# A change to a kernel

A Trainium2 kernel in Tile. Each change is traced through the code before it is run; then its result is given, and at the end why.

## The inputs

From the reference program:

~~~python
D_MODEL = 1024
BATCH = 1
SEQ = 512
DEPTH = 1
HEAD_DIM = 64
A_Q_HEADS = 8
A_KV_HEADS = 2
A_WINDOW = 128
B_GROUPS = ((128, 1), (512, 4), (2048, 16))
B_HEADS_PER_GROUP = 8
A_WIDTH = A_Q_HEADS * HEAD_DIM
B_WIDTH = B_HEADS_PER_GROUP * HEAD_DIM
N_BRANCHES = 2
N_BUCKETS = 32
MAX_DISTANCE = 1024
REL_HEADS = A_Q_HEADS + len(B_GROUPS) * B_HEADS_PER_GROUP
PROJ_SIZES = (A_WIDTH, A_KV_HEADS * HEAD_DIM, A_KV_HEADS * HEAD_DIM,
              len(B_GROUPS) * B_WIDTH, len(B_GROUPS) * B_WIDTH, len(B_GROUPS) * B_WIDTH,
              A_WIDTH, B_WIDTH, N_BRANCHES * D_MODEL)
IN_WIDTH = sum(PROJ_SIZES)
EPS = 1e-6
NEG_INF = -1e30
DEPTH_2 = 2
D_MIX = D_MODEL
A_HEADS = 4
A_WIDTH_2 = A_HEADS * HEAD_DIM
A_CHUNK = 128
B_HEADS = 8
B_DK = 64
B_DV = 64
B_WIDTH_2 = B_HEADS * B_DV
B_CONV = 4
B_CHUNK = 64
C_HEADS = 4
C_DK = 32
C_DV = 64
C_KEY = C_HEADS * C_DK
C_WIDTH = C_HEADS * C_DV
C_RANK = 16
C_TAU = 16.0
C_CHUNK = 64
D_FF = 2816
EPS_2 = 1e-5
def setup_inputs(seed=0):
    out = dict(first_inputs(seed))
    for name, value in second_inputs(seed + 1).items():
        if name != "x":
            out[name + "_2"] = value
    return out
def setup_inputs(seed=0):
    import zlib
    import numpy as np
    out = dict(_drawn_inputs(seed))
    spreads = {}
    factors = {'norm_gain': 8.0,
     'q_norm_a': 8.0,
     'k_norm_a': 8.0,
     'q_norm_b': 8.0,
     'k_norm_b': 8.0,
     'sink_a': 8.0,
     'b_merge': 8.0,
     'sgu_ln_g_2': 8.0,
     'sgu_ln_b_2': 58.326,
     'sgu_b_2': 3.52,
     'gdn_norm_g_2': 2.719,
     'gla_gate_up_2': 3.661,
     'gla_gate_b_2': 8.0,
     'gla_norm_g_2': 5.053}
    for name, (base, spread) in spreads.items():
        noise = np.random.default_rng([zlib.crc32(name.encode()), seed]).standard_normal(out[name].shape)
        drawn = base * np.exp(spread * noise) if base else spread * noise
        out[name] = jnp.asarray(drawn.astype(out[name].dtype))
    for name, factor in factors.items():
        out[name] = (out[name] * factor).astype(out[name].dtype)
    return out
~~~

## The kernel

This version passes the check below. Parts that the changes do not touch are left out, as marked.

~~~python
import math
from contextlib import ExitStack
import numpy as np
import concourse.bass as bass
import concourse.tile as tile
from concourse import mybir
from concourse.masks import make_identity
from concourse._compat import with_exitstack
F32 = mybir.dt.float32
F32R = mybir.dt.float32r
BF16 = mybir.dt.bfloat16
AF = mybir.ActivationFunctionType
# ... lines 13 to 16 left out
T = 512
D = 1024
NT = 4
NEG = -1e30
ALPHA = (2.0 * 2) ** 0.25
# ... lines 22 to 36 left out
def _onehot():
    oh = np.zeros((64, 4, 512), np.float32)
    for g, (w, off, stride, lim, mult) in enumerate(BIAS_SPECS):
        for i in range(w + 127):
            rel = (w - 1 - i) + off
            if abs(rel) <= lim and rel % mult == 0:
                oh[int(_t5_bucket(np.array(rel * stride))), g, i] = 1.0
            else:
                oh[32, g, i] = 1.0
    return oh
# ... lines 47 to 79 left out
def build(ctx, tc, A, out, stage="all"):
    nc = tc.nc
    V, S, G, PE = nc.vector, nc.scalar, nc.gpsimd, nc.tensor
    const = ctx.enter_context(tc.tile_pool(name="const", bufs=1))
    xpool = ctx.enter_context(tc.tile_pool(name="xT", bufs=1))
    ident = const.tile([128, 128], F32, name="ident")
    make_identity(nc, ident)
    mhalf = const.tile([128, 64], F32, name="mhalf")
    G.memset(mhalf, -0.5)
    xTh = xpool.tile([128, 8, T], F32R, name="xTh")
    xTl = xpool.tile([128, 8, T], F32R, name="xTl")
    uid = [0]
    def weights(es, nst, nw, side="left"):
        return pool(es, nm("w"), side), nst, nw
    def nm(s):
        uid[0] += 1
        return f"{s}{uid[0]}"
    def pool(es, name, side="left"):
        return es.enter_context(tc.tile_pool(name=name, bufs=1, side=side, reuse_waits="tile"))
# ... lines 99 to 106 stand in the diff
        return B[name].tile([128, 512], F32, tag="bank", name=nm(name))
    def mmbank():
        return bank("mm")
    def mxbank():
        return bank("mx")
    def bcast(t, n, total_shape=None):
        return t.unsqueeze(len(t.shape)).to_broadcast(list(t.shape) + [n])
    def rows(src):
        n = src.shape[-1]
        return bass.AP(tensor=src.tensor, offset=src.offset, ap=[[0, 128], [1, n]])
    def powhalf(o, i, mul, add):
        n = o.shape[-1]
        G.tensor_scalar(out=o, in0=i, scalar1=mul, scalar2=add, op0=ALU.mult, op1=ALU.add)
        G.tensor_tensor(out=o, in0=o, in1=mhalf[:, 0:n], op=ALU.pow)
    def split(hi, lo, src, eng=None):
        S.activation(hi, src, AF.Copy)
        V.tensor_sub(lo, src, hi.bitcast(F32))
    class Piece:
        def __init__(self, src, k0, nk, c0, ncol, w=None):
            wp, nst, nw = w or WP
            self.hk = nk // 2
            self.parts = []
            for h in range(2):
                r = (k0 + h * self.hk) * 128
                st = wp.tile([128, self.hk, ncol], F32, tag="wst", name=nm("wst"), bufs=nst)
                nc.sync.dma_start(st, src[r:r + self.hk * 128, c0:c0 + ncol].rearrange("(k p) c -> p k c", p=128))
                hi = wp.tile([128, self.hk, ncol], F32R, tag="wh", name=nm("wh"), bufs=nw)
                lo = wp.tile([128, self.hk, ncol], F32R, tag="wl", name=nm("wl"), bufs=nw)
                split(hi, lo, st)
                self.parts.append((hi, lo))
        def at(self, k):
            hi, lo = self.parts[k // self.hk]
            return hi[:, k % self.hk, :], lo[:, k % self.hk, :]
    WP = weights(ctx, 2, 4)
    later = []
    def flush():
        todo = later[:]
        later.clear()
        for f in todo:
            f()
    def mm3(o, ah, al, bh, bl, start, stop):
        mm(o, al, bh, start, False)
        mm(o, ah, bl, False, False)
        mm(o, ah, bh, False, stop)
    def ws_block(src, c0, nm_, sink, nk=8, xh=None, xl=None):
        xh = xTh if xh is None else xh
        xl = xTl if xl is None else xl
        for m in range(0, nm_, 2):
            g = min(2, nm_ - m)
            pc = Piece(src, 0, nk, c0 + m * 128, g * 128)
            ps = [mmbank() for _ in range(g)]
            for kh in range(0, nk, pc.hk):
                for j in range(g):
                    for k in range(kh, kh + pc.hk):
                        wh, wl = pc.at(k)
                        mm3(ps[j], wh[:, j * 128:(j + 1) * 128], wl[:, j * 128:(j + 1) * 128],
# ... lines 163 to 166 left out
    def as_pieces(src, c0, ncol, nk=8):
        per = 4 if ncol > 256 else 8
        return [Piece(src, k1, min(per, nk - k1), c0, ncol) for k1 in range(0, nk, per)]
    def as_block(src, c0, ncol, sink, tok, nk=8, xh=None, xl=None, pcs=None):
        xh = xTh if xh is None else xh
        xl = xTl if xl is None else xl
        per = 4 if ncol > 256 else 8
        pcs = pcs or as_pieces(src, c0, ncol, nk)
        hk = pcs[0].hk
        for t0 in range(0, NT, 2):
            ps = [mmbank() for _ in range(2)]
            for kh in range(0, nk, hk):
                for j in range(2):
                    for k in range(kh, kh + hk):
                        wh, wl = pcs[k // per].at(k % per)
                        mm3(ps[j][:, 0:ncol], xh[:, k, tok(t0 + j)], xl[:, k, tok(t0 + j)], wh, wl, k == 0, k == nk - 1)
# ... lines 183 to 185 left out
    def nat(t):
        return slice(t * 128, (t + 1) * 128)
    def perm(t):
        return slice(t, T, 4)
# ... lines 190 to 192 left out
    def half_T(src, t, h):
        ps = mxbank()
        for j in range(4):
            PE.transpose(ps[:, j * 128:(j + 1) * 128], src[:, (4 * h + j) * 128:(4 * h + j + 1) * 128], ident)
        pv = ps.rearrange("p (k c) -> p k c", k=4)
        split(xTh[:, 4 * h:4 * h + 4, nat(t)], xTl[:, 4 * h:4 * h + 4, nat(t)], pv)
    def open_xr(side):
        A["xres"] = ExitStack()
        A["xr"] = pool(A["xres"], nm("xr"), side).tile([128, NT, D], F32, name=nm("xr"))
    def block1(ahead):
# ... lines 203 to 205 left out
        esw = ExitStack()
        banks(esw, mm=3, mx=4, oa=1)
        dp = ctx.enter_context(tc.tile_pool(name="b1d", bufs=1, space=DRAM))
        with tc.tile_pool(name="b1n", bufs=4, side="right", reuse_waits="tile") as np_:
            gb = np_.tile([128, D], F32, tag="gb", name="gb", bufs=1)
            nc.scalar.dma_start(gb, rows(A["norm_gain"][0]))
            for t in range(NT):
# ... lines 213 to 219 left out
                for h in range(2):
                    hc = slice(h * 512, (h + 1) * 512)
                    V.scalar_tensor_tensor(out=hn[:, hc], in0=xt[:, hc], scalar=rs, in1=gb[:, hc], op0=ALU.mult, op1=ALU.mult)
                    half_T(hn, t, h)
        first = as_pieces(w_in, 0, 512)
# ... lines 225 to 237 left out
        with tc.tile_pool(name="b1b", bufs=1, side="right", reuse_waits="tile") as bp:
            oh = bp.tile([64, 4, 512], F32, name="oh")
# ... lines 240 to 250 left out
        with tc.tile_pool(name="b1e", bufs=1, side="right", reuse_waits="tile") as ep:
# ... lines 252 to 263 left out
        qT = ap.tile([128, 4, T], F32, name="qT")
        def headnorm(ps, nh, outs=None):
# ... lines 266 to 278 left out
        def group(g):
# ... lines 280 to 289 left out
            def put_q(t, ps):
                qn = headnorm(ps, 8)
                def post():
                    tp = mxbank()
# ... lines 294 to 298 left out
            def put_k(t, ps):
                qn = headnorm(ps, 8)
                def post():
                    tp = mxbank()
# ... lines 303 to 311 left out
            def put_kva(t, ps):
                kd = ap.tile([128, 2, 2, 64], F32, tag="kd", name=nm("kd"), bufs=2)
                headnorm(ps[:, 0:128], 2, [kd[:, :, j, :] for j in range(2)])
                def post():
                    tp = mxbank()
# ... lines 317 to 349 left out
            nmx, es, ets, oacc = {}, {}, {}, {}
# ... lines 351 to 384 left out
            def chunks(t):
                lo, hi, _ = span(t)
                return (lo // 128, -(-hi // 128)) if g == 0 else (0, nchunk)
            def turn(t, p):
# ... lines 389 to 392 left out
                if nch <= 2:
                    tp = mxbank()
# ... lines 395 to 400 left out
                else:
                    for j in range(2):
                        tp = mxbank()
# ... lines 404 to 408 left out
            def values(t, p):
# ... lines 410 to 413 left out
                for j in range(2):
                    hc = ((2 * p + j) // 4) * 64 if g == 0 else (2 * p + j) * 64
# ... lines 416 to 438 left out
        for br, c0 in (("a", 5376), ("b", 5888)):
# ... lines 440 to 460 left out
        V.tensor_tensor(out=ea, in0=sinkb.unsqueeze(1).to_broadcast([128, 4, 8]), in1=mst[0], op=ALU.subtract)
# ... lines 462 to 466 left out
        mx = cp.tile([128, 4, 8], F32, name="mxall")
# ... lines 468 to 484 left out
        for br in "ab":
            yh[br] = yp.tile([128, 4, T], F32R, name=f"yh{br}")
            yl[br] = yp.tile([128, 4, T], F32R, name=f"yl{br}")
            gt = gates[br].rearrange("p k c -> p (k c)")
            S.activation(gt, gt, AF.Silu)
        def gate(br, groups):
            for p in range(4):
                y = cp.tile([128, T], F32, tag="y", name=nm("y"), bufs=3)
                for i, g in enumerate(groups):
                    cb = mxbank()
                    mm(cb, psel[:, p, :], chl[g][0], True, False)
                    mm(cb, psel[:, p, :], chl[g][1], False, True)
                    if g == 0:
                        V.tensor_mul(y, oT[g][:, p, :], cb)
                    else:
                        o = y if i == 0 else cp.tile([128, T], F32, tag="y2", name=nm("y2"), bufs=3)
# ... lines 501 to 503 left out
                        if i > 0:
                            G.tensor_tensor(out=y, in0=y, in1=o, op=ALU.add)
                G.tensor_tensor(out=y, in0=y, in1=gates[br][:, p, :], op=ALU.mult)
                split(yh[br][:, p, :], yl[br][:, p, :], y)
        gate("a", (0,))
        gate("b", (1, 2, 3))
        es3.close()
        es0.close()
        open_xr("left")
        mp = pool(es3, "b1m")
        mh = mp.tile([128, 8, T], F32R, name="mh")
        ml = mp.tile([128, 8, T], F32R, name="ml")
        sgm = {}
        def merge_gates(mg):
            for b in range(2):
                def sink(m, ps, b=b):
                    i = b * 8 + mg + m
                    s = sgm[i] = yp.tile([128, T], F32, tag="sgm", name=nm("sgm"), bufs=8)
                    S.activation(s, ps, AF.Sigmoid, bias=bm[:, i:i + 1])
                ws_block(w_in, 6400 + b * 1024 + mg * 128, 2, sink)
        def merge(mg):
            def sink_a(m, ps):
                V.tensor_mul(sgm[mg + m], sgm[mg + m], ps)
            def sink_b(m, ps):
                a, b = sgm[mg + m], sgm[8 + mg + m]
                V.tensor_mul(b, b, ps)
                G.tensor_tensor(out=a, in0=a, in1=b, op=ALU.add)
                split(mh[:, mg + m, :], ml[:, mg + m, :], a)
# ... lines 532 to 538 left out
        es2.close()
        xr = A["xr"]
        for t in range(NT):
            nc.scalar.dma_start(xr[:, t, :], A["x"][0, nat(t), :])
        nxt = ahead()
        for h in range(2):
            def sink(t, ps, h=h):
                xs = xr[:, t, h * 512:(h + 1) * 512]
                V.tensor_add(xs, xs, ps)
                def post():
                    half_T(xr[:, t, :], t, h)
                    S.activation(xs, xs, AF.Copy, scale=2 * ALPHA)
                later.append(post)
            as_block(A["w_out"][0], h * 512, 512, sink, nat, xh=mh, xl=ml)
        flush()
        es3.close()
        esw.close()
        return nxt
    def lnorm(t, po, scale, g, b, pl, done):
        xs = A["xr"][:, t, :]
        st = pl.tile([128, 4], F32, tag="lnst", name=nm("lnst"), bufs=2)
        s0, s1, nmu, rs = (st[:, i:i + 1] for i in range(4))
        hs = [slice(h * 512, (h + 1) * 512) for h in range(2)]
        for h in range(2):
# ... lines 563 to 569 stand in the diff
        V.scalar_tensor_tensor(out=xn, in0=xs, scalar=nmu, in1=g, op0=ALU.add, op1=ALU.mult)
        for h in range(2):
            V.scalar_tensor_tensor(out=xs[:, hs[h]], in0=xn[:, hs[h]], scalar=rs, in1=b[:, hs[h]], op0=ALU.mult, op1=ALU.add)
            if done:
                done(t, h)
    def put_out(t, h):
        hc = slice(h * 512, (h + 1) * 512)
        nc.sync.dma_start(out[0, nat(t), hc], A["xr"][:, t, hc])
    def ln_rows(pl, names, l):
        o = []
        for n in names:
            r = pl.tile([128, D], F32, name=nm("lnr"))
            nc.scalar.dma_start(r, rows(A[n][l]))
            o.append(r)
        return o
    def next_tile(t, scale):
        to_T(A["xr"][:, t, :], t)
        S.activation(A["xr"][:, t, :], A["xr"][:, t, :], AF.Copy, scale=scale)
# ... lines 588 to 630 stand in the diff
            p2 = [Piece(w2, 2 * c, 2, 0, 1024, wf if c == 10 else WP) for c in cs]
            if 10 in cs and ahead:
                nxt = ahead(pre)
            nk = 2 * len(cs)
            for t in range(NT):
                pos = []
                for h in range(2):
                    po = mxbank()
                    for k in range(nk):
                        hh, hl = hs[k // 2]
                        wh, wl = p2[k // 2].at(k % 2)
                        mm3(po, hh[:, k % 2, nat(t)], hl[:, k % 2, nat(t)], wh[:, h * 512:(h + 1) * 512],
                            wl[:, h * 512:(h + 1) * 512], k == 0, k == nk - 1)
                    pos.append(po)
                    if 10 not in cs:
                        xs = xr[:, t, h * 512:(h + 1) * 512]
                        V.tensor_add(xs, xs, po)
                if 10 in cs:
                    if t > 0 and ahead:
                        next_tile(t - 1, scale)
                    lnorm(t, lambda h: pos[h], 0.5, g, b, fp, None if ahead else put_out)
        if ahead:
            next_tile(3, scale)
        esf.close()
        if not nxt or nxt[0] is not es:
            es.close()
        return nxt
    def hview(ap_, h):
        return ap_.rearrange("p (h d) -> p h d", h=h)
# ... lines 660 to 666 stand in the diff
        od = dp.tile([T, 2, 256], F32, name=nm("od"))
        xd = dp.tile([T, D], F32, name=nm("xd"))
        yd = dp.tile([T, D], F32, name=nm("yd"))
        for t in range(NT):
            nc.scalar.dma_start(xd[nat(t), :], A["xr"][:, t, :])
        A["xres"].close()
        M = pool(es0, nm("mix"))
        mk = M.tile([128, 2, 128], F32, name=nm("mk"))
        nc.scalar.dma_start(mk, A["c_masks"][:, 4:6])
        suf, mle, eye16 = mk[:, 0], mk[:, 1, 0:64], mk[:, 1, 80:96]
        even, odd, low, high = (mk[:, 1, i:i + 1] for i in range(64, 68))
        def gates_(n):
            return M.tile([128, NT, 8], F32, name=nm(n))
        beta, lg, eg, ekd, beg, gts, egq, ekl, ekh = (gates_(n) for n in ("beta", "lg", "eg", "ekd", "beg", "gts", "egq", "ekl", "ekh"))
        ekd2 = (ekl, ekh)
        esc = ExitStack()
        C = pool(esc, nm("mixc"), "right")
        es1 = ExitStack()
# ... lines 685 to 695 left out
        def put0(t, ps):
            S.activation(msc[:, t, 0:512], ps, AF.Copy)
        def put1(t, ps):
            S.activation(msc[:, t, 512:800], ps, AF.Copy)
        as_block(w, 2560, 512, put0, nat, pcs=pre)
        as_block(w, 3072, 288, put1, nat)
# ... lines 702 to 705 left out
        S.activation(beta, msc[:, :, 0:8], AF.Exp, scale=-1.0)
        V.tensor_scalar(out=beta, in0=beta, scalar1=1.0, scalar2=None, op0=ALU.add)
        V.reciprocal(beta, beta)
        zd = P1.tile([128, NT, 8], F32, name=nm("zd"))
        V.tensor_tensor(out=zd, in0=msc[:, :, 8:16], in1=dtb[:, 0:1, :].to_broadcast([128, NT, 8]), op=ALU.add)
        softplus_neg(flat(lg), flat(zd))
        V.scalar_tensor_tensor(out=flat(lg), in0=flat(zd), scalar=0.0, in1=flat(lg), op0=ALU.max, op1=ALU.add)
        V.scalar_tensor_tensor(out=lg, in0=lg, scalar=-1.0, in1=dtb[:, 1:2, :].to_broadcast([128, NT, 8]),
                               op0=ALU.mult, op1=ALU.mult)
        ps = bank("fl")
        mm(ps[:, 0:32], tri, flat(lg))
        S.activation(flat(eg), ps[:, 0:32], AF.Exp)
        ps = bank("fl")
        mm(ps[:, 0:32], suf, flat(lg))
        S.activation(flat(ekd), ps[:, 0:32], AF.Exp)
        V.tensor_mul(flat(beg), flat(beta), flat(eg))
        G.tensor_scalar(out=flat(egq), in0=flat(eg), scalar1=0.125, scalar2=None, op0=ALU.mult)
        for o, f in ((ekl, low), (ekh, high)):
            G.tensor_scalar(out=flat(o), in0=flat(ekd), scalar1=f, scalar2=None, op0=ALU.mult)
        gtv = gts.rearrange("q t (a p) -> q t a p", a=2)
        for a, cm in enumerate((ch0, ch1)):
            ps = bank("fl")
            mm(ps[:, 0:32], cm, flat(lg))
# ... lines 729 to 740 left out
        for t in range(NT):
            G.memset(qb[:, t], 0.0)
        cq, ck, cv, cr, cg = (msc[:, :, a:b] for a, b in ((16, 144), (144, 272), (272, 528), (528, 784), (784, 800)))
        def g1(n, *shape):
            return P1.tile([128, *shape], F32, name=nm("gl" + n))
        def g2(n, *shape, bufs=2):
            return P1.tile([128, *shape], F32, tag=f"gl{n}", name=nm("gl" + n), bufs=bufs)
        ps = bank("fl")
        for t in range(NT):
            PE.transpose(ps[0:16, nat(t)], cg[:, t], ident)
        glT = P1.tile([16, T], F32, name=nm("glT"))
        S.activation(glT, ps[0:16, :], AF.Copy)
        ps = bank("fl")
        for t in range(NT):
            mm(ps[:, nat(t)], glT[:, nat(t)], gup)
        la, zl = g1("la", NT, 128), g1("zl", NT, 128)
        V.tensor_tensor(out=zl, in0=ps.rearrange("p (t c) -> p t c", t=NT), in1=gbr.unsqueeze(1).to_broadcast([128, NT, 128]),
                        op=ALU.add)
        softplus_neg(flat(la), flat(zl))
        V.scalar_tensor_tensor(out=flat(la), in0=flat(zl), scalar=0.0, in1=flat(la), op0=ALU.min, op1=ALU.subtract)
        eb, ei, es = zl, g1("ei", NT, 128), g1("es", NT, 128)
        gtc = g1("gtc", NT, 2)
        ps = bank("fl")
        mm(ps, tri, flat(la))
        S.activation(flat(eb), ps, AF.Exp, scale=1.0 / 16)
        S.activation(flat(ei), ps, AF.Exp, scale=-1.0 / 16)
        ps = bank("fl")
        mm(ps, suf, flat(la))
        S.activation(flat(es), ps, AF.Exp, scale=1.0 / 16)
        ps = bank("fl")
# ... lines 771 to 773 left out
        V.scalar_tensor_tensor(out=eb, in0=eb, scalar=32 ** -0.5, in1=cq, op0=ALU.mult, op1=ALU.mult)
# ... lines 775 to 791 left out
        for t in range(NT):
            pp = bank("fl").rearrange("p (h c) -> p h c", h=4)
            mm(pp, kiT[:, t], qb[:, t])
            pt = g2("pt", 4, 128)
            V.tensor_tensor(out=pt, in0=pp, in1=tri.unsqueeze(1).to_broadcast([128, 4, 128]), op=ALU.mult)
            pk = bank("fl")
            for a in range(2):
                mm(pk[:, a * 256:(a + 1) * 256], kdm[:, t, a, :], cv[:, t])
# ... lines 800 to 802 left out
            po = bank("fl")
            for h in range(4):
                mm(po[:, h * 64:(h + 1) * 64], pt[:, h, :], cv[:, t, h * 64:(h + 1) * 64])
            for a in range(2):
                if st is not None:
                    mm(po[a * 64:(a + 1) * 64, 256:512], qdT[:, t * 128 + a * 64:t * 128 + a * 64 + 64], st)
                if 2 * t + a < 7:
                    if st is None:
                        st = kv[:, a, :]
                    else:
                        sn = g2("st", 256, bufs=3)
                        V.scalar_tensor_tensor(out=sn, in0=st, scalar=gtc[:, t, a:a + 1], in1=kv[:, a, :],
                                               op0=ALU.mult, op1=ALU.add)
                        st = sn
            S.activation(og[:, t], po[:, 0:256], AF.Copy)
            r0 = 64 if t == 0 else 0
            V.tensor_add(og[r0:128, t], og[r0:128, t], po[r0:128, 256:512])
        S.activation(cr, cr, AF.Silu)
        G.tensor_tensor(out=cr.rearrange("p t (h d) -> p t h d", h=4), in0=cr.rearrange("p t (h d) -> p t h d", h=4),
# ... lines 822 to 825 left out
        V.tensor_reduce(out=ss, in_=hview(sq, 16), axis=AX.X, op=ALU.add)
        powhalf(ss, ss, 1.0 / 64, 1e-5)
        V.tensor_tensor(out=hview(flat(og), 16), in0=hview(flat(og), 16), in1=bcast(ss, 64), op=ALU.mult)
# ... lines 829 to 832 left out
        ps = bank("fl")
        for h in range(4):
            PE.transpose(ps[:, h * 128:(h + 1) * 128], ws[:, h, :], ident)
        V.tensor_tensor(out=ws, in0=ps.rearrange("p (h c) -> p h c", h=4),
                        in1=triu.unsqueeze(1).to_broadcast([128, 4, 128]), op=ALU.mult)
        sb4 = P1.tile([4, 128], F32, name=nm("sb4"))
        nc.scalar.dma_start(sb4, A["sgu_b_2"][l])
        ps = bank("fl")
        PE.transpose(ps[:, 0:4], sb4, ident[0:4, 0:4])
        sbT = P1.tile([128, 4], F32, name=nm("sbT"))
        S.activation(sbT, ps[:, 0:4], AF.Copy)
# ... lines 844 to 847 left out
        def put_a(t, ps):
            S.activation(aa[:, t], ps, AF.Copy)
        as_block(w, 0, 512, put_a, nat)
# ... lines 851 to 859 left out
        for t in range(NT):
            V.scalar_tensor_tensor(out=av[:, t], in0=av[:, t], scalar=mv[:, t, 0:1], in1=lgr[:, 0, :], op0=ALU.subtract, op1=ALU.mult)
            V.scalar_tensor_tensor(out=av[:, t], in0=av[:, t], scalar=rs[:, t:t + 1], in1=lgr[:, 1, :], op0=ALU.mult, op1=ALU.add)
        for h in range(4):
            hc = slice(h * 64, h * 64 + 64)
            pz = bank("fl")[:, 0:256].rearrange("p (t d) -> p t d", t=NT)
            mm(pz, ws[:, h, :], av[:, :, hc])
            V.scalar_tensor_tensor(out=au[:, :, hc], in0=pz, scalar=sbT[:, h:h + 1], in1=au[:, :, hc],
                                   op0=ALU.add, op1=ALU.mult)
        nc.scalar.dma_start(od[:, 0, :].rearrange("(t p) c -> p t c", p=128), au)
        es1.close()
        cw48 = C.tile([48, 128], F32, name=nm("cw48"))
        nc.scalar.dma_start(cw48, A["gdn_conv_w_2"][l].rearrange("k (c p) -> (k c) p", p=128))
        ps = bank("fl")
        PE.transpose(ps[:, 0:48], cw48, ident[0:48, 0:48])
        cw = C.tile([128, 4, 12], F32, name=nm("cw"))
        S.activation(cw.rearrange("p k c -> p (k c)"), ps[:, 0:48], AF.Copy)
        gng2 = M.tile([128, 1], F32, name=nm("gng2"))
        for j in range(2):
            nc.scalar.dma_start(gng2[j * 64:(j + 1) * 64], A["gdn_norm_g_2"][l].unsqueeze(1))
# ... lines 880 to 887 stand in the diff
            S.activation(y, ps, AF.Copy, scale=cw[:, 3, c:c + 1])
            for k in (2, 1, 0):
                d = 3 - k
                V.scalar_tensor_tensor(out=y[:, d:T], in0=ps[:, 0:T - d], scalar=cw[:, k, c:c + 1], in1=y[:, d:T],
                                       op0=ALU.mult, op1=ALU.add)
            S.activation(y, y, AF.Silu)
            def post():
                tp = bank("fl")
                for t in range(NT):
                    PE.transpose(tp[:, nat(t)], y[:, nat(t)], ident)
                tv = tp.rearrange("a (t j d) -> a t j d", t=NT, j=2)
                if kind == 2:
                    vk[p] = C.tile([128, NT, 2, 2, 64], F32, tag="vk", name=nm("vk"), bufs=3)
                    V.tensor_tensor(out=vk[p][:, :, :, 0, :], in0=tv,
                                    in1=beta[:, :, 2 * p:2 * p + 2].unsqueeze(3).to_broadcast([128, NT, 2, 64]), op=ALU.mult)
                    return
                o = C.tile([128, NT, 2, 64], F32, tag="tk", name=nm("tk"), bufs=4)
                S.activation(o, tv, AF.Square)
                ss = C.tile([128, 8], F32, tag="css", name=nm("css"), bufs=2)
                V.tensor_reduce(out=ss, in_=o.rearrange("a t j d -> a (t j) d"), axis=AX.X, op=ALU.add)
# ... lines 908 to 912 left out
        es3 = ExitStack()
        P3 = pool(es3, nm("mixs"))
        es2 = ExitStack()
# ... lines 916 to 919 left out
        for t in range(NT):
            G.memset(mvz[:, t], 0.0)
        ms32s = [P2.tile([128, 8, 128], F32, name=nm("ms32")) for _ in range(2)]
        y32s = [P2.tile([128, 8, 128], F32, name=nm("y32")) for _ in range(2)]
        ssts = [[P3.tile([128, 128], F32, name=nm("sst")) for _ in range(2)] for _ in range(2)]
        us = [P3.tile([128, NT, 128], F32, name=nm("u")) for _ in range(2)]
        for i in range(2):
            for a in (ms32s[i], y32s[i], *ssts[i]):
                G.memset(a, 0.0)
# ... lines 929 to 932 left out
        def t3(n, tag, shape, bufs=2):
            return P3.tile(shape, F32, tag=tag, name=nm(n), bufs=bufs)
        def units(a):
            return a.rearrange("p t j d -> p (t j d)")
        wT, qT, ub, kd, PT = {}, {}, {}, {}, {}
        def heads(p):
            hs = slice(2 * p, 2 * p + 2)
            k, q, ms32, y32 = ktok[p], qtok[p], ms32s[p % 2], y32s[p % 2]
            wT[p], qT[p] = t3("wT", "wT", [128, T]), t3("qT", "qT", [128, T])
            ub[p], kd[p] = t3("ub", "ub", [128, NT, 2, 64]), t3("kd", "kd", [128, NT, 2, 2, 64])
# ... lines 943 to 948 left out
            E = PT[p] = t3("PT", "PT", [128, NT, 2, 64], 4)
            V.tensor_tensor(out=lgm, in0=overhead(mle), in1=perhead(lg), op=ALU.mult)
            ps = bank("gd")
            mm(ps, suf, units(lgm))
            S.activation(units(E), ps, AF.Exp)
            yield 1
# ... lines 955 to 959 left out
            for src in (k, bk, q):
                tp = bank("gd")
                for t in range(NT):
                    PE.transpose(tp[:, nat(t)], src[:, t].rearrange("p j d -> p (j d)"), ident)
                tv = tp.rearrange("a (n c) -> a n c", n=8)
                if src is k:
                    S.activation(kT, tp, AF.Copy)
                elif src is bk:
                    S.activation(zv[0:64, :, 0, 0, :], tv[0:64], AF.Copy)
                    V.tensor_copy(zv[64:128, :, 0, 1, :], tv[64:128])
                else:
                    S.activation(zv[0:64, :, 1, 0, :], tv[0:64], AF.Copy, scale=0.125)
                    V.tensor_scalar(out=zv[64:128, :, 1, 1, :], in0=tv[64:128], scalar1=0.125, scalar2=None, op0=ALU.mult)
                if src is k:
                    yield 1
            mw = sm("mw", 32)
            for t in range(0, NT, 2):
                kq = bank("gd").rearrange("a (t w j c) -> a t w j c", t=2, w=2, j=2)
                for i in range(2):
                    for a in range(2):
                        r = slice(64 * a, 64 * a + 64)
                        mm(kq[r, i].rearrange("a w j c -> a (w j c)"), kT[:, (t + i) * 128 + 64 * a:(t + i) * 128 + 64 * a + 64],
                           mvz[:, t + i, a].rearrange("a w j d -> a (w j d)"))
                us_ = slice(2 * t, 2 * t + 4)
                for qd_ in range(4):
                    r = slice(32 * qd_, 32 * qd_ + 32)
                    c = slice(32 * (qd_ % 2), 32 * (qd_ % 2) + 32)
                    V.tensor_tensor(out=mw[r, us_, :].rearrange("a (t j) c -> a t j c", j=2), in0=kq[r, :, 0, :, c],
                                    in1=E[r, t:t + 2, :, c], op=ALU.mult)
                for qd_ in (0, 2):
                    r = slice(32 * qd_, 32 * qd_ + 32)
                    r2 = slice(32 * qd_ + 32, 32 * qd_ + 64)
# ... lines 992 to 994 left out
            yield 1
            mc = sm("mc", 16)
            V.tensor_scalar(out=mc, in0=mw[:, :, 0:16], scalar1=even, scalar2=None, op0=ALU.mult)
            V.scalar_tensor_tensor(out=mc, in0=mw[:, :, 16:32], scalar=odd, in1=mc, op0=ALU.mult, op1=ALU.add)
            ms16 = sm("ms16", 32)
            G.memset(ms16[:, :, 0:16], 0.0)
            G.tensor_scalar(out=ms16[:, :, 16:32], in0=mw[:, :, 16:32], scalar1=even, scalar2=None, op0=ALU.mult)
            yc = sm("yc", 16)
            G.tensor_copy(yc, eye16.unsqueeze(1).to_broadcast([128, 8, 16]))
            tmp = sm("ytmp", 16)
            vks = vk[p]
            G.tensor_tensor(out=vks[:, :, :, 1, :], in0=k, in1=perhead(beg), op=ALU.mult)
            G.tensor_tensor(out=q, in0=q, in1=perhead(egq), op=ALU.mult)
            for a in range(2):
                G.tensor_tensor(out=kd[p][:, :, a], in0=k, in1=perhead(ekd2[a]), op=ALU.mult)
            for m0 in range(0, 15, 4):
                ms = range(m0, min(15, m0 + 4))
                gps = bank("gd")
                gv = {m: gps[:, (m - m0) * 128:(m - m0 + 1) * 128].rearrange("a (h s) -> a h s", h=8) for m in ms}
                for m in ms:
                    mm(gv[m], gth[:, m, :], mc)
                yield 1
                for m in ms:
# ... lines 1018 to 1021 left out
                    yield 1
# ... lines 1023 to 1027 left out
            pv = bank("gd")[:, 0:256].rearrange("a (h c) -> a h c", h=8)
            for u in range(8):
                for qd_ in range(4):
                    r = slice(32 * qd_, 32 * qd_ + 32)
                    mm(pv[r, u, :], ms16[r, u, :], tw[r, u, :])
            fw = sm("fw", 32)
            S.activation(fw, pv, AF.Copy)
            yield 1
            pv = bank("gd")[:, 0:256].rearrange("a (h c) -> a h c", h=8)
            for u in range(8):
                for qd_ in range(4):
                    r = slice(32 * qd_, 32 * qd_ + 32)
                    mm(pv[r, u, :], fw[r, u, :], yw[r, u, :])
            for qd_ in range(4):
                r = slice(32 * qd_, 32 * qd_ + 32)
                V.tensor_tensor(out=y32[r, :, r], in0=yw[r], in1=pv[r], op=ALU.subtract)
            yield 1
# ... lines 1045 to 1047 left out
            for lhs, rhs, o in ((y32, fs, vs), (ms32, vs, fs), (y32, fs, None)):
                for hh in range(2):
                    pv = bank("gd")
                    for i in range(4):
                        u = hh * 4 + i
                        mm(pv[:, i * 128:(i + 1) * 128], lhs[:, u, :], rhs[:, u].rearrange("a w d -> a (w d)"))
                    h4 = slice(hh * 4, hh * 4 + 4)
                    if o is not None:
                        S.activation(o[:, h4].rearrange("a u w d -> a (u w d)"), pv, AF.Copy)
                    else:
                        pw = pv.rearrange("a (u w d) -> a u w d", u=4, w=2)
                        for wi, dst_ in ((1, wk), (0, ub[p])):
                            V.tensor_tensor(out=dst_[:, 2 * hh:2 * hh + 2].rearrange("a t j d -> a (t j) d"),
                                            in0=vs[:, h4, wi, :], in1=pw[:, :, wi, :], op=ALU.subtract)
                    yield 1
            for src, dst_ in ((wk, wT[p]), (q, qT[p])):
                tp = bank("gd")
                for t in range(NT):
# ... lines 1066 to 1078 stand in the diff
                ps = bank("gd")
                ubt = ub[p][r, t].rearrange("a j d -> a (j d)")
                if n == 0:
                    V.tensor_copy(u[r, t], ubt)
# ... lines 1083 to 1089 stand in the diff
                    for j in range(2):
                        q = slice(64 * j, 64 * j + 64)
                        pq = ps[q, 128 + 64 * j:192 + 64 * j]
                        if n > 0:
                            V.scalar_tensor_tensor(out=sn[q, q], in0=so[q, q], scalar=gtv[q, t, a, p:p + 1], in1=pq,
                                                   op0=ALU.mult, op1=ALU.add)
                        else:
# ... lines 1097 to 1105 stand in the diff
            powhalf(ss, ss, 1.0 / 64, 1e-5)
            V.tensor_tensor(out=o.rearrange("a t j d -> a (t j) d"), in0=po.rearrange("a (u d) -> a u d", d=64),
# ... lines 1108 to 1119 stand in the diff
                for g_ in list(gens):
                    if next(g_, 0) == 0:
                        gens.remove(g_)
                n += 1
                if fill is not None and n % every == 0:
                    next(fill, 0)
                if n % 3 == 2:
                    flush()
            for _ in fill or ():
                pass
            flush()
        def qkvz(kinds, m0, m1):
            for kind in kinds:
                ws_block(w, (512, 1024, 1536, 2048)[kind] + m0 * 128, m1 - m0,
                         lambda m, ps, kind=kind: put_qkv(kind, m0 + m, ps))
        wo = A["w_out_2"][l]
        def wout(ks, pcs, t, h):
            po = mmbank()
            hc = slice(h * 512, (h + 1) * 512)
            for k in ks:
                wh, wl = pcs[k - k % 2].at(k % 2)
                mm3(po, xTh[:, k, nat(t)], xTl[:, k, nat(t)], wh[:, hc], wl[:, hc], k == ks[0], k == ks[-1])
            return po
        def pieces(ks):
            return {k: Piece(wo, k, 2, 0, 1024) for k in ks[::2]}
        def ac():
            for t in range(NT):
                oa = C.tile([128, 4, 128], F32, tag="cy", name=nm("oa"), bufs=3)
                nc.scalar.dma_start(oa.rearrange("p k c -> p (k c)"), od[nat(t)].rearrange("t a c -> t (a c)"))
                ps = mmbank()
                for i in range(4):
                    PE.transpose(ps[:, i * 128:(i + 1) * 128], oa[:, i], ident)
                pv = ps.rearrange("p (k c) -> p k c", k=4)
                for i, k in ((0, 0), (2, 6)):
                    split(xTh[:, k:k + 2, nat(t)], xTl[:, k:k + 2, nat(t)], pv[:, i:i + 2])
                yield 1
            ks = (0, 1, 6, 7)
            pcs = pieces(ks)
# ... lines 1158 to 1166 stand in the diff
        qkvz((1, 0, 2), 2, 4)
        qkvz((3,), 0, 4)
# ... lines 1169 to 1205 stand in the diff
    order = [(f"{n}{l}", l) for l in range(2) for n in "fmg"]
    opens = {"f": lambda l, *a: open_ffn(l, "ffn1", *a), "g": lambda l, *a: open_ffn(l, "ffn2", *a),
             "m": lambda l, *a: as_pieces(A["w_in_2"][l], 2560, 512)}
    runs = {"f": lambda l, *a: ffn(l, "ffn1", "ln1", *a), "g": lambda l, *a: ffn(l, "ffn2", "ln3", *a), "m": mixer}
    def opener(i):
        return lambda *a: opens[order[i][0][0]](order[i][1], *a)
    pre = block1(opener(0))
    for i, (name, l) in enumerate(order):
        if name == stage or i == len(order) - 1:
            runs[name[0]](l, pre)
            break
        pre = runs[name[0]](l, pre, opener(i + 1), ALPHA if order[i + 1][0][0] == "m" else 2 * ALPHA)
    A["xres"].close()
@with_exitstack
def blocks_kernel(ctx: ExitStack, tc: tile.TileContext, args, out):
    build(ctx, tc, args, out)
# ... lines 1222 to 1226 left out
def kernel(**inputs):
# ... lines 1228 to 1231 left out
    for name in _INS + list(CONSTS):
        a = np.ascontiguousarray(CONSTS[name] if name in CONSTS else inputs[name])
        arrays[f"in_{name}_dram"] = a
        args[name] = nc.dram_tensor(f"in_{name}_dram", a.shape, mybir.dt.from_np(a.dtype), kind="ExternalInput").ap()
    out = nc.dram_tensor("out_0_dram", (1, T, D), F32, kind="ExternalOutput").ap()
# ... lines 1237 to 1240 left out
~~~

## The check

Each version is built for the chip and then run in the instruction-level simulator with its race detector on. The run must end, and the outputs must be finite and agree with the reference within bounds. A version can fail by a data race, a semaphore race, a deadlock, NaN or inf, wrong values, a read of memory that it has not written, or a refusal by the build. The simulator fills memory that was never written with NaN and refuses most reads of bytes that still belong to an earlier tile. Tile gives a tile its slot at its first write; tiles of one tag take their slots in the order in which the code first writes them, while other ready work may be reordered; a deadlock over slots is found when the kernel is built.

## Change 1, to the kernel above

~~~diff
--- before.py
+++ after.py
@@ -99,8 +99,9 @@
     def mm(o, a, b, start=True, stop=True):
         PE.matmul(o, a, b, start=start, stop=stop)
     B = {}
-    def banks(es, **n):
-        B.clear()
+    def banks(es, keep=(), **n):
+        for name in [k for k in B if k not in keep]:
+            del B[name]
         for name, bufs in n.items():
             B[name] = es.enter_context(tc.tile_pool(name=nm("ps" + name), bufs=bufs, space=PSUM, reuse_waits="tile"))
     def bank(name):
@@ -563,7 +564,7 @@
             V.tensor_tensor_reduce(out=xs[:, hs[h]], in0=po(h), in1=xs[:, hs[h]], scale=scale, scalar=0.0 if h == 0 else s0,
                                    op0=ALU.add, op1=ALU.add, accum_out=s0 if h == 0 else s1)
         V.tensor_scalar(out=nmu, in0=s1, scalar1=-1.0 / D, scalar2=None, op0=ALU.mult)
-        xn = pl.tile([128, D], F32, tag="lnx", name=nm("lnx"), bufs=2)
+        xn = pl.tile([128, D], F32, tag="lnx", name=nm("lnx"), bufs=1)
         sq = pl.tile([128, D], BF16, tag="lnq", name=nm("lnq"), bufs=1)
         S.activation(sq, xs, AF.Square, bias=nmu, accum_out=rs)
         powhalf(rs, rs, 1.0 / D, 1e-5)
@@ -588,43 +589,49 @@
     def open_ffn(l, f, pre=None):
         es, w = pre[0:2] if pre else (ExitStack(), None)
         w = w or weights(es, 3, 5, "right")
-        return es, w, [Piece(A[f"{f}_{n}_2"][l], 0, 8, 0, 256, wp) for n, wp in (("w1", w), ("w3", WP if pre else w))]
+        return es, w, [Piece(A[f"{f}_{n}_2"][l], 0, 8, 0, 256, wp) for n, wp in (("w1", w), ("w3", WP if pre else w))], []
+    def hidden_tiles(pl, bufs):
+        return tuple(pl.tile([128, 2, T], F32R, tag=n, name=nm(n), bufs=bufs) for n in ("hh", "hl"))
+    def prod(o, pc, j, n0, n1):
+        for k in range(8):
+            wh, wl = pc.at(k)
+            mm3(o, wh[:, j * 128:(j + 1) * 128], wl[:, j * 128:(j + 1) * 128], xTh[:, k, n0:n1],
+                xTl[:, k, n0:n1], k == 0, k == 7)
+    def act(sa, pa, pb, oh, ol):
+        S.activation(sa, pa, AF.Silu)
+        V.tensor_mul(sa, sa, pb)
+        split(oh, ol, sa)
+    def hidden_half(pl, pre, n0, bufs):
+        if not pre[3]:
+            pre[3].extend(hidden_tiles(pl, bufs))
+        hh, hl = pre[3]
+        ab = [mmbank().rearrange("p (j n) -> p j n", j=2) for _ in range(2)]
+        for i in range(2):
+            for j in range(2):
+                prod(ab[i][:, j, :], pre[2][i], j, n0, n0 + 256)
+        sa = pl.tile([128, T], F32, tag="sa", name=nm("sa"), bufs=min(bufs, 2)).rearrange("p (j n) -> p j n", j=2)
+        act(sa, ab[0], ab[1], hh[:, :, n0:n0 + 256], hl[:, :, n0:n0 + 256])
     def ffn(l, f, ln, pre, ahead=None, scale=None):
         w1, w3, w2 = (A[f"{f}_{w}_2"][l] for w in ("w1", "w3", "w2"))
         xr = A["xr"]
-        es, wf, first = pre
+        es, wf = pre[0:2]
         nxt = None
         esf = ExitStack()
         banks(esf, mm=3, mx=5)
         fp = pool(esf, nm("ffn"), "right")
         g, b = ln_rows(fp, (ln + "_g_2", ln + "_b_2"), l)
         def hidden(c):
-            pcs = first if c == 0 else [Piece(w, 0, 8, c * 256, 256, wf) for w in (w1, w3)]
-            hh = fp.tile([128, 2, T], F32R, tag="hh", name=nm("hh"), bufs=3)
-            hl = fp.tile([128, 2, T], F32R, tag="hl", name=nm("hl"), bufs=3)
-            def prod(o, pc, j, n0, n1):
-                for k in range(8):
-                    wh, wl = pc.at(k)
-                    mm3(o, wh[:, j * 128:(j + 1) * 128], wl[:, j * 128:(j + 1) * 128], xTh[:, k, n0:n1],
-                        xTl[:, k, n0:n1], k == 0, k == 7)
-            def act(pa, pb, oh, ol, shape):
-                sa = fp.tile([128, T], F32, tag="sa", name=nm("sa"), bufs=2).rearrange(*shape[0], **shape[1])
-                S.activation(sa, pa, AF.Silu)
-                V.tensor_mul(sa, sa, pb)
-                split(oh, ol, sa)
             if c == 0:
-                for n0 in (0, 256):
-                    ab = [mmbank().rearrange("p (j n) -> p j n", j=2) for _ in range(2)]
-                    for i in range(2):
-                        for j in range(2):
-                            prod(ab[i][:, j, :], pcs[i], j, n0, n0 + 256)
-                    act(ab[0], ab[1], hh[:, :, n0:n0 + 256], hl[:, :, n0:n0 + 256], (("p (j n) -> p j n",), {"j": 2}))
-            else:
-                for j in range(2):
-                    ab = [mmbank() for _ in range(2)]
-                    for i in range(2):
-                        prod(ab[i], pcs[i], j, 0, T)
-                    act(ab[0], ab[1], hh[:, j, :], hl[:, j, :], (("p n -> p n",), {}))
+                for n0 in (256,) if pre[3] else (0, 256):
+                    hidden_half(fp, pre, n0, 3)
+                return pre[3]
+            pcs = [Piece(w, 0, 8, c * 256, 256, wf) for w in (w1, w3)]
+            hh, hl = hidden_tiles(fp, 3)
+            for j in range(2):
+                ab = [mmbank() for _ in range(2)]
+                for i in range(2):
+                    prod(ab[i], pcs[i], j, 0, T)
+                act(fp.tile([128, T], F32, tag="sa", name=nm("sa"), bufs=2), ab[0], ab[1], hh[:, j, :], hl[:, j, :])
             return hh, hl
         for cs in ((0,), (1, 2), (3, 4), (5, 6), (7, 8), (9, 10)):
             hs = [hidden(c) for c in cs]
@@ -660,7 +667,9 @@
     def mixer(l, pre, ahead=None, scale=None):
         w = A["w_in_2"][l]
         esw = ExitStack()
-        banks(esw, mm=3, gd=3, fl=2)
+        esg = ExitStack()
+        banks(esw, mm=3)
+        banks(esg, ("mm",), gd=3, fl=2)
         B["mx"] = B["fl"]
         es0 = ExitStack()
         dp = es0.enter_context(tc.tile_pool(name=nm("mixd"), bufs=1, space=DRAM))
@@ -880,8 +889,9 @@
         qtok, ktok, vk, zs = {}, {}, {}, {}
         def put_qkv(kind, p, ps):
             if kind == 3:
-                zs[p] = M.tile([128, T], F32, name=nm("zs"))
-                S.activation(zs[p], ps, AF.Silu)
+                if p % 2 == 0:
+                    zs[p // 2] = (M if p else C).tile([128, 2, T], F32, name=nm("zs"))
+                S.activation(zs[p // 2][:, p % 2], ps, AF.Silu)
                 return
             c = kind * 4 + p
             y = C.tile([128, T], F32, tag="cy", name=nm("cy"), bufs=3)
@@ -1066,13 +1076,18 @@
                     PE.transpose(tp[:, nat(t)], src[:, t].rearrange("a j d -> a (j d)"), ident)
                 S.activation(dst_, tp, AF.Copy)
                 yield 1
+        pos = {}
         def scan(p):
             sst, u = ssts[p % 2], us[p % 2]
-            po = bank("fl")
             for t in range(NT):
                 G.memset(u[64:128, t], 0.0)
             for n in range(8):
                 t, a = n // 2, n % 2
+                if n % 4 == 0 and p % 2 == 0:
+                    pos[p // 2, n // 4] = bank("fl")
+                po = pos[p // 2, n // 4]
+                c0 = (p % 2) * 256 + (t % 2) * 128
+                first, last = p % 2 == 0 and n % 4 < 2, p % 2 == 1 and n % 4 > 1
                 r = slice(64 * a, 64 * a + 64)
                 tk = slice(64 * n, 64 * n + 64)
                 so, sn = sst[n % 2], sst[(n + 1) % 2]
@@ -1083,7 +1098,7 @@
                 else:
                     mm(ps[r, 0:128], wT[p][:, tk], so)
                     V.tensor_tensor(out=u[r, t], in0=ubt, in1=ps[r, 0:128], op=ALU.subtract)
-                    mm(po[r, nat(t)], qT[p][:, tk], so, n == 1, False)
+                    mm(po[r, c0:c0 + 128], qT[p][:, tk], so, first, False)
                 yield 1
                 if n < 7:
                     mm(ps[:, 128:256], kd[p][:, t, a].rearrange("a j d -> a (j d)"), u[:, t])
@@ -1097,9 +1112,13 @@
                             V.tensor_copy(sn[q, q], pq)
                 for j in range(2):
                     c = slice(64 * j, 64 * j + 64)
-                    mm(po[r, t * 128 + 64 * j:t * 128 + 64 * j + 64], PT[p][r, t, j, :], u[r, t, c], n == 0 and j == 0, n >= 6 and j == 1)
+                    mm(po[r, c0 + 64 * j:c0 + 64 * j + 64], PT[p][r, t, j, :], u[r, t, c], first and n == 0 and j == 0, last and j == 1)
                 yield 1
-            o = t3("o", "o", [128, NT, 2, 64])
+                if n % 4 == 3 and p % 2 == 1:
+                    outputs(p // 2, t // 2)
+        def outputs(b, h):
+            po = pos[b, h]
+            o = t3("o", "o", [128, 4, 2, 64], 1)
             S.activation(units(o), po, AF.Square)
             ss = t3("oss", "oss", [128, 8])
             V.tensor_reduce(out=ss, in_=o.rearrange("a t j d -> a (t j) d"), axis=AX.X, op=ALU.add)
@@ -1108,12 +1127,15 @@
                             in1=bcast(ss, 64), op=ALU.mult)
             def post():
                 tp = bank("fl")
-                for t in range(NT):
-                    PE.transpose(tp[:, nat(t)], o[:, t].rearrange("a j d -> a (j d)"), ident)
-                V.scalar_tensor_tensor(out=zs[p], in0=tp, scalar=gng2, in1=zs[p], op0=ALU.mult, op1=ALU.mult)
-                split(xTh[:, 2 + p, :], xTl[:, 2 + p, :], zs[p])
+                for i in range(4):
+                    PE.transpose(tp[:, nat(i)], o[:, i].rearrange("a j d -> a (j d)"), ident)
+                hc = slice(h * 256, h * 256 + 256)
+                z = zs[b][:, :, hc]
+                V.scalar_tensor_tensor(out=z, in0=tp.rearrange("a (w c) -> a w c", w=2), scalar=gng2, in1=z,
+                                       op0=ALU.mult, op1=ALU.mult)
+                ks = slice(2 + 2 * b, 4 + 2 * b)
+                split(xTh[:, ks, hc], xTl[:, ks, hc], z)
             later.append(post)
-            yield 1
         def weave(*gens, fill=None, every=1):
             gens, n = list(gens), 0
             while gens:
@@ -1158,9 +1180,11 @@
             for t in range(NT):
                 for h in range(2):
                     po = wout(ks, pcs, t, h)
+                    hc = slice(h * 512, (h + 1) * 512)
                     ya = C.tile([128, 512], F32, tag="cy", name=nm("ya"), bufs=3)
-                    S.activation(ya, po, AF.Copy)
-                    nc.scalar.dma_start(yd[nat(t), h * 512:(h + 1) * 512], ya)
+                    nc.scalar.dma_start(ya, xd[nat(t), hc])
+                    V.tensor_add(ya, ya, po)
+                    nc.scalar.dma_start(yd[nat(t), hc], ya)
                     yield 1
         qkvz((1, 0, 2), 0, 2)
         weave(heads(0), heads(1))
@@ -1169,37 +1193,41 @@
         weave(heads(2), heads(3), scan(0), scan(1), fill=ac(), every=3)
         es2.close()
         esc.close()
+        esg.close()
+        banks(esg, ("mm",), gd=2, fl=2, mx=1)
         open_xr("right")
         xr = A["xr"]
         es4 = ExitStack()
         P4 = pool(es4, nm("mixo"))
         for t in range(NT):
-            nc.scalar.dma_start(xr[:, t, :], xd[nat(t), :])
-            ya = P4.tile([128, D], F32, tag="lnx", name=nm("ya"), bufs=2)
-            nc.scalar.dma_start(ya, yd[nat(t), :])
-            G.tensor_tensor(out=xr[:, t, :], in0=xr[:, t, :], in1=ya, op=ALU.add)
+            nc.scalar.dma_start(xr[:, t, :], yd[nat(t), :])
         g, b = ln_rows(P4, ("ln2_g_2", "ln2_b_2"), l)
+        pcs = pieces((2, 3))
         def pairs01():
-            pcs = pieces((2, 3))
-            for t in range(NT):
+            for t in range(2):
                 for h in range(2):
                     po = wout((2, 3), pcs, t, h)
                     xs = xr[:, t, h * 512:(h + 1) * 512]
                     V.tensor_add(xs, xs, po)
                     yield 1
         weave(scan(2), scan(3), fill=pairs01(), every=3)
-        pcs = pieces((4, 5))
+        pcs.update(pieces((4, 5)))
         nxt = ahead() if ahead else None
         for t in range(NT):
-            pos = [wout((4, 5), pcs, t, h) for h in range(2)]
+            po = [wout((4, 5) if t < 2 else (2, 3, 4, 5), pcs, t, h) for h in range(2)]
             if t > 0 and ahead:
                 next_tile(t - 1, scale)
-            lnorm(t, lambda h: pos[h], 1.0, g, b, P4, None if ahead else put_out)
+            lnorm(t, lambda h: po[h], 1.0, g, b, P4, None if ahead else put_out)
+            if t == 2 and ahead:
+                if t == 1:
+                    next_tile(1, scale)
+                hidden_half(pool(nxt[0], nm("hid"), "right"), nxt, 0, 1)
         if ahead:
             next_tile(3, scale)
         es4.close()
         es3.close()
         es0.close()
+        esg.close()
         esw.close()
         return nxt
     A = dict(A)
~~~

### Trace

1. The diff, in order.
   - `banks` takes `keep` and deletes only the other names.
   - `lnx` drops from 2 buffers to 1.
   - `open_ffn` returns a fourth item, a list. `hidden_tiles`, `prod`, `act` and `hidden_half` move out of `ffn`.
   - `hidden(0)` can start from tiles already half filled.
   - `mixer` splits PSUM: `mm=3` on `esw`; `gd=3, fl=2` on `esg`.
   - `zs` becomes two tiles `[128, 2, T]`, the first in `C`, the second in `M`.
   - `scan` puts two pairs in one `fl` bank, one bank per half of the tokens. `outputs(b, h)` does the normalisation; tag `o` has 1 buffer.
   - `ac` folds `xd` into `yd`.
   - `esg` is closed and refilled with `gd=2, fl=2, mx=1`; `pairs01` covers t = 0, 1; the final loop uses four k for t ≥ 2 and calls `hidden_half` at t = 2.

2. PSUM budget and names. First phase: 3 + 3 + 2 = 8 banks. `banks(esg, ("mm",), gd=2, fl=2, mx=1)` follows `esg.close()`: 3 + 2 + 2 + 1 = 8. `keep` retains `B["mm"]`, whose pool is still open in `esw`; the stale alias `B["mx"] = B["fl"]` is deleted and `mx` gets its own pool. Could a postponed `post` hold a closed pool? It calls `bank("fl")` when it runs, and `weave` ends with `flush()`, before `esg.close()`. `ffn` calls `banks(esf, ...)` with empty `keep`, so all names are replaced there.

3. Shared accumulation bank. `first = p % 2 == 0 and n % 4 < 2`.
   - p=0, n=0: no `qT` product; `PT` j=0 writes `po[0:64, 0:64]` with start; j=1 writes columns 64:128 without.
   - p=1, n=0: columns 256:384, rows 0:64, no start.
   - p=0, n=1: `qT` product on rows 64:128 with start; p=1, n=1 follows without.
   - n=2, 3: columns 128:256 and 384:512, no start.
   - n=4, 5 start a second bank likewise, on the `qT` product; n=7 is the last trip.

   Question: do the products without start land on clear bits? By the Trainium skill's PSUM page, a first matmul clears the 2 KiB bank on the quadrants it writes. A start on rows 0:64 therefore clears the p=1 columns there too, and leaves rows 64:128 alone. Each later first write of a column overwrites; subsequent ones add.

4. Does the start of p=0 always precede the products of p=1? `weave` resumes `scan(0)` before `scan(1)` in every round, and both have the same yields, so the start is written first. Tile tracks same-bank pairs within a tensor and keeps two TensorE instructions in queue order. The PSUM page says matmuls start and complete in program order. No other start falls between: p=0 starts only at n%4 of 0 and 1, on different quadrants. On row tiles, both scans' `PT` products at one n use the same rows `r`, and the next n's `PT` writes the other 64 rows of its bank, on different quadrants. Closed, on the order of emission.

5. Is `po` complete when `outputs` reads it? `scan(1)` calls `outputs(0, 0)` after the second yield of n=3. In that round `scan(0)` has already resumed past its own n=3 and begun n=4, which writes `pos[0, 1]`, the other slot. At n=7, `scan(0)` has ended. `t // 2` is 0 for n=3 and 1 for n=7, matching `n // 4`. Complete both times.

6. Slots of `fl` and `o`. Order of first writes: `pos[0,0]`, `pos[0,1]`, `tp`, `tp`. The first `tp` needs `pos[0,0]` released: its last readers are the `Square` and the `tensor_tensor` of `outputs(0,0)`, both earlier in the code and independent of `tp`. For `o` with one buffer, the second write needs the first `post`'s transposes to exist. `outputs(b,0)` and `outputs(b,1)` are 8 rounds apart and `flush()` runs every third round, so the `post` is in place. The G `powhalf` could sit beside a `kd[2]` write waiting for `kd[0]`; that release hangs on scan products only, not on `outputs`. No cycle appears.

7. Layout. Column `(p % 2) * 256 + (t % 2) * 128 + 64j + d` is block i = 2w + t%2 of `o`. Transposing gives features by tokens at `nat(i)`, and `"a (w c) -> a w c"` gives c = 128(t%2) + token. That meets `zs[b][:, w, h*256 + c]`, and `xTh[:, 2+2b:4+2b, hc]` has the same `[128, 2, 256]` shape. `tp` is the only PSUM input of the `scalar_tensor_tensor`. `zs[0]` lives in `C`; its last use is in a `post` flushed before `esc.close()`. `zs[1]` is in `M`, under `es0`.

8. `gd=2` in the last weave: `scan(2)` and `scan(3)` each hold one `ps`. The next n's `ps` needs the previous one of the same scan, whose last readers (`sn` updates) are traced before it. Two are enough. `mx=1`: each `half_T` takes one bank and its `split` frees it. The body of `to_T` is left out.

9. `ac` and `yd`. `ya` is loaded from `xd`, added with `po`, stored: all 4 × 2 blocks, and `for _ in fill` exhausts `ac`. Then `xr` is loaded from `yd`, equal to the old `xd + ya`. `xd` was fully written at the top of `mixer`.

10. Final loop. t < 2: `pairs01` adds k = 2, 3 and the loop k = 4, 5. t ≥ 2: all four. `pcs` has keys 2 and 4 and `pcs[k - k % 2]` finds them. The two pieces hold 4 of the 4 `wh`/`wl` slots of `WP` to the end. Does `ahead()` ask `WP` for more? The mixer is followed by `g`, and `opener` passes no `pre`, so both first pieces use `w`: 4 of 5 slots. No deadlock.

11. `hidden_half` at t == 2 reads `xTh[:, k, 0:256]`. Is tile 1 transposed by then? `next_tile(t - 1, scale)` with t=2 ran just before `lnorm`, and tile 0 at t=1. The inner `if t == 1` is dead code and not needed. The two `mm` banks it takes follow the readers of `po`, with 3 in the pool. `wout` for t=3 reads columns 384:512, untouched until `next_tile(3)`.

12. In `ffn`, `pre[3]` is filled, so only n0 = 256 is computed, into the same `hh`, `hl`; without it both halves run. Columns 256:512 of `xTh` come from `next_tile(2)` and `next_tile(3)`. `hid` is opened on `nxt[0]` above the weights on the right side and closes before them. It stays open through the next `ffn1`, whose list is fresh and empty.

13. Space per partition at the mixer's end: `hid` adds 4096 + 4096 + 2048 = 10240 bytes. Removed: half of `zs` from `M` 4096, one `o` 2048, one `lnx` 4096, together 10240. The sum is unchanged there. In `ffn`: xT 32, WP 40, xr 16, w 52, hid 10, fp about 42, total about 192 KiB plus constants, against about 208. During the first weave `C` grows 4096, `M` shrinks 4096 and `o` shrinks 2048.

14. Weighing: no fault is found. The riskiest access is the p=1 product without start in the bank that p=0 opens; it closes on `first = p % 2 == 0 and n % 4 < 2` together with `weave` resuming p=0 first. What remains is space in parts left out and the order the scheduler keeps on that bank. The forecast is a pass.

Verdict before the run: it passes the check (chance of passing: 82 in 100).

### Result

The version passed the check.

## Why change 1 passed

A near version was refused by the build:

~~~text
ValueError: Not enough space for pool "w1851" with 80 kb per partition, max_allocated=0 in MemoryType.SB. There was 52.8125 kb per partition left
  Pool allocated at kernel.py:98
  line 1266, in kernel: blocks_kernel(tc, args, out)
~~~

From that version to this one:

~~~diff
--- before.py
+++ after.py
@@ -565,5 +565,5 @@
                                    op0=ALU.add, op1=ALU.add, accum_out=s0 if h == 0 else s1)
         V.tensor_scalar(out=nmu, in0=s1, scalar1=-1.0 / D, scalar2=None, op0=ALU.mult)
-        xn = pl.tile([128, D], F32, tag="lnx", name=nm("lnx"), bufs=2)
+        xn = pl.tile([128, D], F32, tag="lnx", name=nm("lnx"), bufs=1)
         sq = pl.tile([128, D], BF16, tag="lnq", name=nm("lnq"), bufs=1)
         S.activation(sq, xs, AF.Square, bias=nmu, accum_out=rs)
@@ -591,6 +591,6 @@
         w = w or weights(es, 3, 5, "right")
         return es, w, [Piece(A[f"{f}_{n}_2"][l], 0, 8, 0, 256, wp) for n, wp in (("w1", w), ("w3", WP if pre else w))], []
-    def hidden_tiles(pre):
-        return tuple(pre[1][0].tile([128, 2, T], F32R, tag=n, name=nm(n), bufs=3) for n in ("hh", "hl"))
+    def hidden_tiles(pl, bufs):
+        return tuple(pl.tile([128, 2, T], F32R, tag=n, name=nm(n), bufs=bufs) for n in ("hh", "hl"))
     def prod(o, pc, j, n0, n1):
         for k in range(8):
@@ -598,12 +598,11 @@
             mm3(o, wh[:, j * 128:(j + 1) * 128], wl[:, j * 128:(j + 1) * 128], xTh[:, k, n0:n1],
                 xTl[:, k, n0:n1], k == 0, k == 7)
-    def act(pre, pa, pb, oh, ol, shape):
-        sa = pre[1][0].tile([128, T], F32, tag="sa", name=nm("sa"), bufs=2).rearrange(*shape[0], **shape[1])
+    def act(sa, pa, pb, oh, ol):
         S.activation(sa, pa, AF.Silu)
         V.tensor_mul(sa, sa, pb)
         split(oh, ol, sa)
-    def hidden_half(pre, n0):
+    def hidden_half(pl, pre, n0, bufs):
         if not pre[3]:
-            pre[3].extend(hidden_tiles(pre))
+            pre[3].extend(hidden_tiles(pl, bufs))
         hh, hl = pre[3]
         ab = [mmbank().rearrange("p (j n) -> p j n", j=2) for _ in range(2)]
@@ -611,5 +610,6 @@
             for j in range(2):
                 prod(ab[i][:, j, :], pre[2][i], j, n0, n0 + 256)
-        act(pre, ab[0], ab[1], hh[:, :, n0:n0 + 256], hl[:, :, n0:n0 + 256], (("p (j n) -> p j n",), {"j": 2}))
+        sa = pl.tile([128, T], F32, tag="sa", name=nm("sa"), bufs=min(bufs, 2)).rearrange("p (j n) -> p j n", j=2)
+        act(sa, ab[0], ab[1], hh[:, :, n0:n0 + 256], hl[:, :, n0:n0 + 256])
     def ffn(l, f, ln, pre, ahead=None, scale=None):
         w1, w3, w2 = (A[f"{f}_{w}_2"][l] for w in ("w1", "w3", "w2"))
@@ -624,13 +624,13 @@
             if c == 0:
                 for n0 in (256,) if pre[3] else (0, 256):
-                    hidden_half(pre, n0)
+                    hidden_half(fp, pre, n0, 3)
                 return pre[3]
             pcs = [Piece(w, 0, 8, c * 256, 256, wf) for w in (w1, w3)]
-            hh, hl = hidden_tiles(pre)
+            hh, hl = hidden_tiles(fp, 3)
             for j in range(2):
                 ab = [mmbank() for _ in range(2)]
                 for i in range(2):
                     prod(ab[i], pcs[i], j, 0, T)
-                act(pre, ab[0], ab[1], hh[:, j, :], hl[:, j, :], (("p n -> p n",), {}))
+                act(fp.tile([128, T], F32, tag="sa", name=nm("sa"), bufs=2), ab[0], ab[1], hh[:, j, :], hl[:, j, :])
             return hh, hl
         for cs in ((0,), (1, 2), (3, 4), (5, 6), (7, 8), (9, 10)):
@@ -891,5 +891,5 @@
             if kind == 3:
                 if p % 2 == 0:
-                    zs[p // 2] = M.tile([128, 2, T], F32, name=nm("zs"))
+                    zs[p // 2] = (M if p else C).tile([128, 2, T], F32, name=nm("zs"))
                 S.activation(zs[p // 2][:, p % 2], ps, AF.Silu)
                 return
@@ -1085,6 +1085,6 @@
                 t, a = n // 2, n % 2
                 if n % 4 == 0 and p % 2 == 0:
-                    pos[p // 2] = bank("fl")
-                po = pos[p // 2]
+                    pos[p // 2, n // 4] = bank("fl")
+                po = pos[p // 2, n // 4]
                 c0 = (p % 2) * 256 + (t % 2) * 128
                 first, last = p % 2 == 0 and n % 4 < 2, p % 2 == 1 and n % 4 > 1
@@ -1118,6 +1118,6 @@
                     outputs(p // 2, t // 2)
         def outputs(b, h):
-            po = pos[b]
-            o = t3("o", "o", [128, 4, 2, 64])
+            po = pos[b, h]
+            o = t3("o", "o", [128, 4, 2, 64], 1)
             S.activation(units(o), po, AF.Square)
             ss = t3("oss", "oss", [128, 8])
@@ -1222,5 +1222,5 @@
                 if t == 1:
                     next_tile(1, scale)
-                hidden_half(nxt, 0)
+                hidden_half(pool(nxt[0], nm("hid"), "right"), nxt, 0, 1)
         if ahead:
             next_tile(3, scale)
~~~

The place that broke in the near version was SBUF space. There, `hidden_tiles` and `act` took `hh`, `hl` and `sa` from `pre[1][0]`, the weights pool. That pool holds 3 + 5 + 5 slots of 4 KiB, 52 KiB; three `hh` and three `hl` of 4 KiB and two `sa` of 2 KiB add 28 KiB. The sum is the message's 80 kb, against 52.8125 kb left. The rule, that a pool must fit what is left, comes from the message.

In this version the weights pool stays at 52 KiB and `hidden_half(pool(nxt[0], nm("hid"), "right"), nxt, 0, 1)` opens 4 + 4 + 2 = 10 KiB. Another 10 KiB is freed: one `lnx` (4), one `o` (2), and `zs[0]` moved from `M` to `C` (4), which `esc.close()` releases. If the refused pool was the one the mixer opens through `ahead()`, which is likely, 62 KiB meets 62.8125.

The near version also kept `pos[p // 2]`. `scan(0)` starts n = 4 before `scan(1)` calls `outputs(0, 0)`, so the new bank would have been read. The refusal came first, so this was not run; the key `pos[p // 2, n // 4]` prevents it.

On a chip. No chip run of this version is shown, and a pass in the simulator leaves that open.

The trace in hindsight. Step 13 decided the space: its 10240 bytes added and 10240 removed recount exactly, and its ffn sum, 32 + 40 + 16 + 52 + 10 + 42 = 192 KiB, also holds. It formed no total at the mixer's end, where the likely margin is only 0.8125 KiB. Step 5 closed the other risk, the bank key, with the right round order. Step 8 rested on the left-out body of `to_T`, and step 6 found no cycle without listing every edge. The pass settles both for the checker, as well as the order assumed in step 4.

To carry over. When tiles move into a pool that stays open across phases, add up slots times bytes for that pool and count which other pools are open at the same time. When interleaved generators share a bank table, key it by everything that changes before the last reader.
